# A change to a kernel

A Trainium2 kernel in Tile for eight cores. Each change is traced through the code before it is run; then its result is given, and at the end why.

## The inputs

From the reference program:

~~~python
D_MODEL = 1024
BATCH = 1
SEQ = 1024
DEPTH = 1
CHUNK = 64
EPS = 1e-6
SSD_WIDTH = D_MODEL
SSD_HEAD_DIM = 64
SSD_HEADS = SSD_WIDTH // SSD_HEAD_DIM
SSD_GROUPS = 2
SSD_STATE = 128
SSD_CONV = 4
SSD_XBC = SSD_WIDTH + 2 * SSD_GROUPS * SSD_STATE
SC_WIDTH = D_MODEL
SC_GROUPS = 16
SC_CONV = 3
MIX_WIDTH = SSD_WIDTH + SC_WIDTH
IN_SIZES = (SSD_WIDTH, SSD_XBC, SSD_HEADS, SC_WIDTH, SC_WIDTH, SC_WIDTH)
IN_COLS = SSD_WIDTH + SSD_XBC + SSD_HEADS + 3 * SC_WIDTH
FFN_HIDDEN = 2816
FFN_CONV = 3
DT_MIN = 0.001
DT_MAX = 0.1
kernel_name = "hybrid_ssd_shortconv_adaln_block"
_first_inputs = setup_float32
_narrow_inputs = setup_float32
~~~

The reference program's inputs, by name, type and shape, before any split over the cores:

~~~text
x: bfloat16 [1, 1024, 1024]
c: bfloat16 [1, 1024]
w_ada: bfloat16 [1, 1024, 6144]
b_ada: bfloat16 [1, 6144]
norm1_w: bfloat16 [1, 1024]
w_in: bfloat16 [1, 1024, 5648]
ssd_conv_w: bfloat16 [1, 4, 1536]
ssd_conv_b: bfloat16 [1, 1536]
dt_bias: bfloat16 [1, 16]
a_log: bfloat16 [1, 16]
d_skip: bfloat16 [1, 16]
ssd_norm_w: bfloat16 [1, 1024]
sc_conv_w: bfloat16 [1, 3, 1024]
sc_norm_w: bfloat16 [1, 1024]
w_out: bfloat16 [1, 2048, 1024]
norm2_w: bfloat16 [1, 1024]
w_up: bfloat16 [1, 1024, 5632]
ffn_conv_w: bfloat16 [1, 3, 5632]
ffn_conv_b: bfloat16 [1, 5632]
w_down: bfloat16 [1, 2816, 1024]
final_norm_w: bfloat16 [1024]
~~~

## The kernel

This version passes the check below.

~~~python
import itertools
from contextlib import ExitStack
import ml_dtypes
import numpy as np
import concourse.bass as bass
from concourse import mybir
from concourse.replica_groups import get_cc_xor_peer_info
BF = mybir.dt.bfloat16
F32 = mybir.dt.float32
AF = mybir.ActivationFunctionType
ALU = mybir.AluOpType
AX = mybir.AxisListType
G8 = [list(range(8))]
ALL = ("core_a", "core_b", "hbm")
EPS = 1e-6
NB = 11
RH = 66
def input_shard_spec():
    return {
        "c": (None, ALL),
        "w_ada": (None, ALL, None),
        "dt_bias": (None, ALL),
        "a_log": (None, ALL),
        "d_skip": (None, ALL),
        "sc_conv_w": (None, None, ALL),
        "sc_norm_w": (None, ALL),
        "w_down": (None, "hbm", None),
    }
def _consts():
    k = np.arange(128)
    ident = np.eye(128)
    tri = (k[:, None] <= k[None, :]).astype(np.float32)
    gt = (k[:, None] > k[None, :]).astype(np.float32)
    blk = ((k[:, None] // 64) == (k[None, :] // 64)).astype(np.float32)
    ones = np.ones((128, 128))
    return np.concatenate([ident, tri, gt, blk, ones], axis=1).astype(ml_dtypes.bfloat16)
def kernel(tc, ins, outs):
    ET = mybir.EngineType
    with tc.manual_schedule(engines={ET.PE, ET.Activation, ET.DVE, ET.SP, ET.Pool}):
        _kernel(tc, ins, outs)
def _kernel(tc, ins, outs):
    nc = tc.nc
    V, S, G, T, SP = nc.vector, nc.scalar, nc.gpsimd, nc.tensor, nc.sync
    POOL = [mybir.EngineType.Pool]
    NL = "natural_log_exp_and_others"
    with ExitStack() as es:
        cp = es.enter_context(tc.sbuf_pool(name="const", bufs=1))
        wp = es.enter_context(tc.sbuf_pool(name="wts", bufs=1))
        md = es.enter_context(tc.sbuf_pool(name="mid", bufs=1))
        wop = es.enter_context(tc.sbuf_pool(name="wout", bufs=1))
        es_early = ExitStack()
        ep = es_early.enter_context(tc.sbuf_pool(name="early", bufs=1))
        wk = es_early.enter_context(tc.sbuf_pool(name="work", bufs=1))
        ps = es.enter_context(tc.psum_pool(name="ps", bufs=1))
        def mm_ps(shape, dt=F32, name="mmp"):
            return ps.tile(shape, dt, name=name, tag="mm", bufs=3)
        def s_ps(shape, dt=F32, name="sp"):
            return ps.tile(shape, dt, name=name, tag="s", bufs=2)
        def tp_ps(shape, name="tpp"):
            return ps.tile(shape, BF, name=name, tag="tp", bufs=1)
        gates, opened = {}, {}
        def add_dep(d, ins_):
            tc.add_manual_dep(d.ins, ins_.ins.name,
                              mybir.DependencyInfo(mybir.DependencyClass.Sync, mybir.DependencyReason.DATA), reason="pace loads")
        def gated(key, ins_):
            if key in opened:
                add_dep(ins_, opened[key])
            else:
                gates.setdefault(key, []).append(ins_)
            return ins_
        def open_gate(key, ins_):
            opened.setdefault(key, ins_)
            for d in gates.pop(key, []):
                add_dep(d, ins_)
        c_t = cp.tile([128, 1], BF, name="c_t")
        S.dma_start(out=c_t[:], in_=ins["c"][0].rearrange("(p o) -> p o", o=1))
        w_ada = ins["w_ada"][0]
        wa = []
        def load_wa(q):
            t = ep.tile([128, 2048], BF, name=f"wa{q}", tag="wa", bufs=2)
            SP.dma_start(out=t[:], in_=w_ada[:, 2048 * q:2048 * (q + 1)])
            wa.append(t)
        x = ins["x"][0]
        xts = {}
        def load_x(i):
            t = ep.tile([128, 1024], BF, name=f"xt{i}")
            SP.dma_start(out=t[:], in_=x[i * 128:(i + 1) * 128, :])
            xts[i] = t
        S.preload_act_table_set(NL)
        vr = cp.tile([80, 128], BF, name="vr")
        G.dma_start(out=vr[32:80, :], in_=ins["b_ada"][0].rearrange("(k p) -> k p", p=128))
        for r0, nm in ((0, "norm1_w"), (8, "norm2_w"), (24, "ssd_norm_w")):
            G.dma_start(out=vr[r0:r0 + 8, :], in_=ins[nm][0].rearrange("(k p) -> k p", p=128))
        G.dma_start(out=vr[16:24, :], in_=ins["final_norm_w"][:].rearrange("(k p) -> k p", p=128))
        cm_d = nc.inline_tensor(_consts(), name="cmat")
        cm = cp.tile([128, 5, 128], BF, name="cm")
        load_x(0)
        load_wa(0)
        load_x(1)
        load_x(2)
        load_x(3)
        SP.dma_start(out=cm[:], in_=cm_d[:, :].rearrange("p (a f) -> p a f", a=5))
        ident, tri, gt, blk, ones = (cm[:, i, :] for i in range(5))
        dtb = cp.tile([128, 2], BF, name="dtb")
        alg = cp.tile([128, 2], BF, name="alg")
        G.dma_start(out=dtb[:], in_=ins["dt_bias"][0:1, :].to_broadcast([128, 2]))
        G.dma_start(out=alg[:], in_=ins["a_log"][0:1, :].to_broadcast([128, 2]))
        pid = SP.partition_id()
        gid = G.partition_id()
        win = ins["w_in"][0]
        def load_win(col, n, name, gate=None):
            t = ep.tile([128, 8, n + 2 if n == 64 else n], BF, name=name)
            d = SP.dma_start(out=t[:, :, 0:n], in_=win[:, bass.ds(pid * n + col, n)].rearrange("(k p) f -> p k f", p=128))
            if gate:
                gated(gate, d)
            return t
        xh = ep.tile([64, 1024], BF, name="xh")
        SP.dma_start(out=xh[:], in_=x[bass.ds(pid * 64 + 512, 64), :])
        w_bc = load_win(2048, 64, "w_bc", "mod")
        SP.dma_start(out=w_bc[:, :, 64:66], in_=win[:, bass.ds(pid * 2 + 2560, 2)].rearrange("(k p) f -> p k f", p=128))
        cb5 = cp.tile([5, 64], BF, name="cb5")
        SP.dma_start(out=cb5[0:4, :], in_=ins["ssd_conv_w"][0][:, bass.ds(pid * 64 + 1024, 64)])
        SP.dma_start(out=cb5[4:5, :], in_=ins["ssd_conv_b"][0:1, bass.ds(pid * 64 + 1024, 64)])
        w_xs = load_win(1024, 128, "w_xs")
        cr = cp.tile([9, 128], BF, name="cr")
        SP.dma_start(out=cr[0:4, :], in_=ins["ssd_conv_w"][0][:, bass.ds(pid * 128, 128)])
        SP.dma_start(out=cr[4:5, :], in_=ins["ssd_conv_b"][0:1, bass.ds(pid * 128, 128)])
        SP.dma_start(out=cr[5:8, :], in_=ins["sc_conv_w"][0])
        SP.dma_start(out=cr[8:9, :], in_=ins["sc_norm_w"][:, :])
        dsk = cp.tile([128, 1], BF, name="dsk")
        for h in range(2):
            SP.dma_start(out=dsk[h * 64:(h + 1) * 64, :], in_=ins["d_skip"][0:1, h:h + 1].to_broadcast([64, 1]))
        w_z = load_win(0, 128, "w_z")
        w_sc = load_win(3600, 128, "w_sc")
        w_sh = load_win(4624, 128, "w_sh")
        w_sb = load_win(2576, 128, "w_sb", "bc0")
        load_wa(1)
        load_wa(2)
        mk_np = np.ones((8, 128), np.float32)
        mk_np[0] = 0.0
        mk_d = nc.inline_tensor(mk_np, name="halomask")
        mk = cp.tile([128, 1], F32, name="mk")
        SP.dma_start(out=mk[:], in_=mk_d[bass.ds(pid, 1), :].rearrange("a (p o) -> (a p) o", o=1))
        xo = {}
        for h in range(2):
            t = ep.tile([RH, 1024], BF, name=f"xo{h}")
            SP.dma_start(out=t[2:RH, :], in_=x[bass.ds(pid * 64 + 512 * h, 64), :])
            if h == 0:
                SP.dma_start(out=t[0:2, :], in_=x[bass.ds((pid * 64 + 1022) % 1024, 2), :])
            else:
                SP.dma_start(out=t[0:2, :], in_=x[bass.ds(pid * 64 + 510, 2), :])
            xo[h] = t
        fr = cp.tile([88, 128], BF, name="fr")
        par = pid % 2
        wo = {}
        def load_wo(j, gate=None):
            t = wop.tile([128, 2, 1024], BF, name=f"wo{j}")
            d = SP.dma_start(out=t[:], in_=ins["w_out"][0][j * 256:(j + 1) * 256, :].rearrange("(k p) f -> p k f", p=128))
            if gate:
                gated(gate, d)
            wo[j] = t
        for j in range(8):
            load_wo(j, "bc1" if j == 4 else None)
        wug, wuv = {}, {}
        wup = ins["w_up"][0]
        def load_wu(pool, b0, nb, gate=None):
            for dct, off in ((wug, 0), (wuv, 2816)):
                t = pool.tile([128, 8, nb * 128], BF, name=f"wu{off}_{b0}")
                d = SP.dma_start(out=t[:], in_=wup[:, bass.ds(par * 1408 + off + b0 * 128, nb * 128)].rearrange("(k p) f -> p k f", p=128))
                if gate:
                    gated(gate, d)
                    gate = None
                for b in range(nb):
                    dct[b0 + b] = (t, b)
        for t in range(4):
            src = ins["ffn_conv_w"][0][t:t + 1, :] if t < 3 else ins["ffn_conv_b"][0:1, :]
            for gv in range(2):
                d = SP.dma_start(out=fr[t * 22 + gv * 11:t * 22 + gv * 11 + 11, :],
                                 in_=src[:, bass.ds(par * 1408 + gv * 2816, 1408)].rearrange("t (k p) -> (t k) p", p=128))
                if t + gv == 0:
                    gated("bc1", d)
        load_wu(wp, 0, 2)
        load_wu(wp, 2, 3, "y0")
        epst = cp.tile([128, 1], F32, name="epst")
        V.memset(epst[:], EPS)
        c_e = cp.tile([128, 1], F32, name="c_e")
        S.activation(c_e[:], c_t[:], AF.Exp, scale=-1.0)
        oe = [md.tile([128, 8, 512], BF, name=f"oe{q}") for q in range(2)]
        V.tensor_scalar(c_e[:], c_e[:], 1.0, None, op0=ALU.add)
        V.reciprocal(c_e[:], c_e[:])
        c_a = cp.tile([128, 1], BF, name="c_a")
        V.tensor_tensor(c_a[:], c_t[:], c_e[:], op=ALU.mult)
        xs_raw = wk.tile([128, 3 + 1024], BF, name="xs_raw")
        bc_raw = wk.tile([66, 3 + 1024], BF, name="bc_raw")
        t_raw = wk.tile([128, 2 + 1024], BF, name="t_raw")
        G.memset(xs_raw[:, 0:3], 0.0)
        G.memset(bc_raw[:, 0:3], 0.0)
        G.memset(t_raw[:, 0:2], 0.0)
        st_f = [wk.tile([128, 128], F32, name=f"st_f{i}") for i in range(2)]
        st_b = [wk.tile([128, 128], BF, name=f"st_b{i}") for i in range(9)]
        G.memset(st_f[0][:], 0.0)
        G.memset(st_b[0][:], 0.0)
        ysx = [wk.tile([128, 8, RH], BF, name=f"ysx{h}") for h in range(2)]
        ycx = [wk.tile([128, 8, RH], BF, name=f"ycx{h}") for h in range(2)]
        G.memset(ysx[0][:, 0, 0:2], 0.0)
        G.memset(ycx[0][:, 0, 0:2], 0.0)
        yrs = [md.tile([128, 8, RH], BF, name=f"yrs{h}") for h in range(2)]
        yrc = [md.tile([128, 8, RH], BF, name=f"yrc{h}") for h in range(2)]
        vp = V.partition_id()
        mod = cp.tile([128, 48], F32, name="mod")
        mine = {}
        every = {}
        D = [{}, {}]
        def mod_mm(q0, nq):
            nb = nq * 16
            pp = (mm_ps if q0 else s_ps)([128, nb])
            for j in range(nb):
                T.matmul(pp[:, j:j + 1], wa[q0 + j // 16][:, (j % 16) * 128:(j % 16 + 1) * 128], c_a[:], start=True, stop=True)
            mine[q0] = pp
        def mod_ag(q0, nq):
            nb = nq * 16
            m = cp.tile([128, nb], F32, name=f"mine{q0}")
            d = V.tensor_copy(m[:], mine[q0][:])
            if q0 == 0:
                open_gate("mod", d)
            ev = cp.tile([128, 8, nb], F32, name=f"every{q0}")
            with tc.collective(replica_groups=G8, shared_outs=[ev[:]], sems=1) as cc:
                cc.remote_dma_broadcast_einops(ev[:], m[:], remote_sem=cc.sems[0], repeat="R p f -> S p R f")
                cc.wait_inc(cc.sems[0], 16, acquire=[ev[:]])
            every[q0] = ev
        def mod_sum(q0, nq):
            b0, nb = q0 * 16, nq * 16
            sl = mod[:, b0:b0 + nb]
            V.tensor_reduce(sl, every[q0][:].rearrange("p r f -> p f r"), axis=AX.X, op=ALU.add)
            V.tensor_tensor(sl, sl, bada[:, b0:b0 + nb], op=ALU.add)
        hT = ep.tile([128, 8, 512], BF, name="hT")
        hTo = ep.tile([128, 8, 64], BF, name="hTo")
        hT1 = ep.tile([128, 8, 8, 64], BF, name="hT1")
        def hcol(h, k, c0=0, c1=8):
            return hT1[:, c0:c1, k, :] if h else hT[:, k, c0 * 64:c1 * 64].rearrange("p (r f) -> p r f", f=64)
        def xh_stat():
            r = wk.tile([64, 1], F32, name="rsh")
            j = wk.tile([128, 1024], BF, name="junk")
            S.activation(j[0:64, :], xh[:], AF.Square, accum_out=r[:])
            D[1]["rsh"] = r
        def xh_scale():
            r = D[1]["rsh"]
            S.activation(r[:], r[:], AF.Ln, bias=epst[0:64, :], scale=1.0 / 1024)
            S.activation(r[:], r[:], AF.Exp, scale=-0.5)
            V.tensor_scalar(xh[:], xh[:], r[:], None, op0=ALU.mult)
        def xh_trans():
            tp = ps.tile([128, 8, 64], BF, name="tph", tag="yo", bufs=1)
            for k in range(8):
                T.transpose(tp[:, k, :], xh[:, k * 128:(k + 1) * 128], ident[0:64, 0:64])
            D[1]["tph"] = tp
        def xh_mod():
            tp = D[1]["tph"]
            V.tensor_tensor(hTo[:], tp[:], a1[:].unsqueeze(2).to_broadcast([128, 8, 64]), op=ALU.mult)
            V.tensor_tensor(hTo[:], hTo[:], sh1.unsqueeze(2).to_broadcast([128, 8, 64]), op=ALU.add)
        def x_sq(h, dve, ts):
            if "rsx" not in D[h]:
                D[h]["rsx"] = wk.tile([128, 5], F32, name="rsx", bufs=2)
            r = D[h]["rsx"]
            for i in ts:
                if i == "3s":
                    xt = xts[h * 4 + 3]
                    j = wk.tile([128, 1024], BF, name="junkv")
                    S.activation(j[:, 0:512], xt[:, 0:512], AF.Square, accum_out=r[:, 3:4])
                    V.scalar_tensor_tensor(j[:, 512:1024], xt[:, 512:1024], 1.0, xt[:, 512:1024], op0=ALU.mult, op1=ALU.mult, accum_out=r[:, 4:5])
                    V.tensor_tensor(r[:, 3:4], r[:, 3:4], r[:, 4:5], op=ALU.add)
                elif i in dve:
                    j = wk.tile([128, 1024], BF, name="junkv")
                    V.scalar_tensor_tensor(j[:], xts[h * 4 + i][:], 1.0, xts[h * 4 + i][:], op0=ALU.mult, op1=ALU.mult, accum_out=r[:, i:i + 1])
                else:
                    j = wk.tile([128, 1024], BF, name="junk")
                    S.activation(j[:], xts[h * 4 + i][:], AF.Square, accum_out=r[:, i:i + 1])
        def x_rstd(h, ts):
            rs = D[h]["rsx"][:, ts[0]:ts[-1] + 1]
            S.activation(rs, rs, AF.Ln, bias=epst[:], scale=1.0 / 1024)
            S.activation(rs, rs, AF.Exp, scale=-0.5)
        def x_scale(h, ts):
            for i in ts:
                V.tensor_scalar(xts[h * 4 + i][:], xts[h * 4 + i][:], D[h]["rsx"][:, i:i + 1], None, op0=ALU.mult)
        def x_trans(h, act_ks, ks):
            for k in ks:
                tg = ("mm", "s", "mm", "yd", "mm", "s", "yo", "mm")[k] if h == 0 else "mm"
                tp = ps.tile([128, 512], BF, name="tpx", tag=tg, bufs={"mm": 3, "s": 2}.get(tg, 1))
                for i in range(4):
                    T.transpose(tp[:, i * 128:(i + 1) * 128], xts[h * 4 + i][:, k * 128:(k + 1) * 128], ident)
                o = hT[:, k, :]
                if k in act_ks:
                    S.activation(o, tp[:], AF.Identity, bias=sh1[:, k:k + 1], scale=a1[:, k:k + 1])
                else:
                    V.tensor_scalar(o, tp[:], a1[:, k:k + 1], sh1[:, k:k + 1], op0=ALU.mult, op1=ALU.add)
        def proj(wt, h, n=128, pp=None, ks=range(8)):
            pp = pp or mm_ps([n, 512])
            for k in ks:
                T.matmul(pp[:].rearrange("p (r f) -> p r f", f=64), wt[:, k, :], hcol(h, k), start=(k == 0), stop=(k == 7))
            return pp
        def diag(name, n, cols):
            t = cp.tile([n, len(cols), n], BF, name=name)
            for j, col in enumerate(cols):
                V.tensor_scalar(t[:, j, :], ident[0:n, 0:n], col, None, op0=ALU.mult)
            return t
        def conv(raw, dg, h, n=128):
            pp = mm_ps([n, 512], name="cvp")
            nt = dg.shape[1]
            for j in range(nt):
                T.matmul(pp[:], dg[:, j, :], raw[0:n, h * 512 + j:h * 512 + j + 512], start=(j == 0), stop=(j == nt - 1))
            return pp
        def a2a(parts):
            with tc.collective(replica_groups=G8, shared_outs=[dst[h][:] for _, dst, h in parts], sems=len(parts)) as cc:
                for sem, (src, dst, h) in zip(cc.sems, parts):
                    halo(src, h)
                    cc.remote_dma_broadcast_einops(dst[h][:], src[h][:], remote_sem=sem, rearrange="R p S f -> S p R f")
                for sem, (src, dst, h) in zip(cc.sems, parts):
                    cc.wait_inc(sem, 16, acquire=[dst[h][:]])
        def halo(ext, h):
            G.tensor_copy(ext[h][:, 1:8, 0:2], ext[h][:, 0:7, 64:66])
            if h == 1:
                G.tensor_copy(ext[1][:, 0, 0:2], ext[0][:, 7, 64:66])
        def flat(t):
            return t.rearrange("p c h -> p (c h)")
        def dt_mm(h):
            dps = s_ps([128, 4, 2])
            for c in range(4):
                c0 = 3 + h * 512 + c * 128
                T.matmul(dps[:, c, :], bc_raw[64:66, c0:c0 + 128], ident[64:66, 64:66], start=True, stop=True)
            v = wk.tile([128, 4, 2], F32, name="v", bufs=2)
            V.tensor_tensor(v[:], dps[:], dtb[:].unsqueeze(1).to_broadcast([128, 4, 2]), op=ALU.add)
            e = wk.tile([128, 4, 2], F32, name="e", bufs=2)
            V.scalar_tensor_tensor(e[:], v[:], -1.0, v[:], op0=ALU.mult, op1=ALU.min)
            S.activation(e[:], e[:], AF.Exp)
            S.activation(e[:], e[:], AF.Ln, bias=1.0)
            D[h]["v"], D[h]["e"] = v, e
        def dt_post(h):
            v, e = D[h]["v"], D[h]["e"]
            dt = wk.tile([128, 4, 2], F32, name="dt", bufs=2)
            V.scalar_tensor_tensor(dt[:], v[:], 0.0, e[:], op0=ALU.max, op1=ALU.add)
            a = wk.tile([128, 4, 2], F32, name="a", bufs=2)
            V.tensor_tensor(a[:], dt[:], aneg[:].unsqueeze(1).to_broadcast([128, 4, 2]), op=ALU.mult)
            ab = wk.tile([128, 4, 2], BF, name="ab", bufs=2)
            V.tensor_copy(ab[:], a[:])
            abc = wk.tile([128, 8, 128], BF, name="abc", bufs=1)
            V.tensor_copy(abc[:], flat(ab[:]).unsqueeze(2).to_broadcast([128, 8, 128]))
            ag = wk.tile([128, 8, 128], BF, name="ag", bufs=1)
            V.tensor_tensor(ag[:], abc[:], gt.unsqueeze(1).to_broadcast([128, 8, 128]), op=ALU.mult)
            D[h].update(dt=dt, ab=ab, abc=abc, ag=ag)
        def seg_a(h):
            ab, abc = D[h]["ab"], D[h]["abc"]
            dps2 = s_ps([128, 2, 8])
            T.matmul(dps2[:, 0, :], gt, flat(ab[:]), start=True, stop=True)
            T.matmul(dps2[:, 1, :], ones, flat(ab[:]), start=True, stop=True)
            dec = wk.tile([128, 2, 8], F32, name="dec", bufs=2)
            S.activation(dec[:], dps2[:], AF.Exp)
            E = []
            for hd in range(2):
                ep_ = ps.tile([128, 512], F32, name="ep_", tag="yo", bufs=1) if hd == 0 else s_ps([128, 512])
                for c in range(4):
                    T.matmul(ep_[:, c * 128:(c + 1) * 128], abc[:, 2 * c + hd, :], tri, start=True, stop=True)
                et = wk.tile([128, 512], BF, name=f"E{hd}", bufs=1)
                S.activation(et[:], ep_[:], AF.Exp)
                E.append(et)
            D[h].update(dec=dec, E=E)
        def seg_b(h):
            ag, L = D[h]["ag"], []
            for hd in range(2):
                sp_ = (mm_ps if h and hd else s_ps)([128, 4, 128])
                for c in range(4):
                    T.matmul(sp_[:, c, :], ag[:, 2 * c + hd, :], tri, start=True, stop=True)
                lt = wk.tile([128, 4, 128], BF, name=f"L{hd}", bufs=2)
                S.activation(lt[:], sp_[:], AF.Exp)
                L.append(lt)
            D[h].update(L=L)
        def bc_proj(h):
            bcp = proj(w_bc, h, 66)
            S.activation(bc_raw[:, 3 + h * 512:3 + (h + 1) * 512], bcp[:], AF.Copy)
        def xs_proj(h):
            xs_proj_mm(h)
            xs_proj_ev(h)
        def xs_proj_mm(h):
            D[h]["xsp"] = proj(w_xs, h)
        def xs_proj_ev(h):
            xsp = D[h]["xsp"]
            S.activation(xs_raw[:, 3 + h * 512:3 + (h + 1) * 512], xsp[:], AF.Copy)
        def bc_conv(h):
            D[h]["bcv"] = conv(bc_raw, dg_bc, h, 64)
        def bc_send(h):
            if "bcv" not in D[h]:
                bc_conv(h)
            cv = D[h]["bcv"]
            bcs = wk.tile([64, 512], BF, name="bcs", bufs=2)
            open_gate(f"bc{h}", S.activation(bcs[:], cv[:], AF.Silu, bias=cbc[:, 4:5]))
            rec = wk.tile([64, 8, 512], BF, name="rec")
            parts = [(rec[:], bcs[:])]
            if h == 0:
                parts.append((hT1[:].rearrange("p r k f -> p r (k f)"), hTo[:].rearrange("p k f -> p (k f)")))
            with tc.collective(replica_groups=G8, shared_outs=[p[0] for p in parts], sems=len(parts)) as cc:
                for sem, (dst, src) in zip(cc.sems, parts):
                    cc.remote_dma_broadcast_einops(dst, src, remote_sem=sem, repeat="R p f -> S p R f")
                for sem, (dst, src) in zip(cc.sems, parts):
                    cc.wait_inc(sem, 16, acquire=[dst])
            D[h]["rec"] = rec
        def bc_select(h):
            BC = wk.tile([128, 2, 512], BF, name="BC", bufs=2)
            q = D[h]["rec"][:].rearrange("p (a b) f -> p a b f", b=4)
            g2 = (vp // 4) * 2
            V.tensor_copy(BC[0:64], q[:, :, bass.ds(g2, 1), :].rearrange("p a b f -> p (a b) f"))
            V.tensor_copy(BC[64:128], q[:, :, bass.ds(g2 + 1, 1), :].rearrange("p a b f -> p (a b) f"))
            D[h]["BC"] = BC
        def xs_conv(h):
            cv = conv(xs_raw, dg_xs, h)
            D[h]["xsT"] = xsT = wk.tile([128, 512], BF, name="xsT", bufs=2)
            open_gate(f"xs{h}", S.activation(xsT[:], cv[:], AF.Silu, bias=crc[:, 4:5]))
        def z_proj(h):
            zp = proj(w_z, h)
            D[h]["zs"] = zs = wk.tile([128, 512], BF, name="zs", bufs=2)
            S.activation(zs[:], zp[:], AF.Silu)
        def xs_trans(h):
            xsT, dt = D[h]["xsT"], D[h]["dt"]
            xp = tp_ps([128, 4, 128])
            for c in range(4):
                T.transpose(xp[:, c, :], xsT[:, c * 128:(c + 1) * 128], ident)
            xdt = wk.tile([128, 8, 64], BF, name="xdt", bufs=2)
            V.tensor_tensor(xdt[:], xp[:].rearrange("p c (h f) -> p (c h) f", h=2),
                            flat(dt[:]).unsqueeze(2).to_broadcast([128, 8, 64]), op=ALU.mult)
            D[h]["xdt"] = xdt
        def xs_w(h):
            xdt, dec = D[h]["xdt"], D[h]["dec"]
            xw = wk.tile([128, 8, 64], BF, name="xw", bufs=2)
            V.tensor_tensor(xw[:], xdt[:], dec[:, 0, :].unsqueeze(2).to_broadcast([128, 8, 64]), op=ALU.mult)
            D[h]["xw"] = xw
        def cb_a(h):
            BC = D[h]["BC"]
            bp = tp_ps([128, 4, 128])
            for c in range(4):
                T.transpose(bp[:, c, :], BC[:, 0, c * 128:(c + 1) * 128], ident)
            Bs = wk.tile([128, 4, 128], BF, name="Bs", bufs=2)
            V.tensor_copy(Bs[:], bp[:])
            cbp_ = ps.tile([128, 4, 128], F32, name="cbp_", tag="yd", bufs=1)
            for c in range(4):
                T.matmul(cbp_[:, c, :], BC[:, 0, c * 128:(c + 1) * 128], BC[:, 1, c * 128:(c + 1) * 128], start=True, stop=True)
            cbm = wk.tile([128, 4, 128], BF, name="cbm")
            V.tensor_tensor(cbm[:], cbp_[:], tri.unsqueeze(1).to_broadcast([128, 4, 128]), op=ALU.mult)
            D[h]["cbm"] = cbm
            D[h]["Bs"] = Bs
        def cb_b(h):
            for hd in range(2):
                V.tensor_tensor(D[h]["L"][hd][:], D[h]["L"][hd][:], D[h]["cbm"][:], op=ALU.mult)
        def ssd_a(h):
            d = D[h]
            BC, L, Bs, xdt, xw, dec = d["BC"], d["L"], d["Bs"], d["xdt"], d["xw"], d["dec"]
            Sp = s_ps([128, 4, 128])
            for c in range(4):
                T.matmul(Sp[:, c, :], Bs[:, c, :], xw[:, 2 * c:2 * c + 2, :].rearrange("p h f -> p (h f)"), start=True, stop=True)
            yd = ps.tile([128, 512], F32, name="yd", tag="yd", bufs=1)
            T.matmul(yd[:], dg_sk[:, 0, :], d["xsT"][:], start=True, stop=False)
            for c in range(4):
                cs = slice(c * 128, (c + 1) * 128)
                for hd in range(2):
                    T.matmul(yd[hd * 64:(hd + 1) * 64, cs], xdt[:, 2 * c + hd, :], L[hd][:, c, :], start=False, stop=False)
            for c in range(4):
                gc = h * 4 + c
                cs = slice(c * 128, (c + 1) * 128)
                old, new = st_f[gc % 2], st_f[(gc + 1) % 2]
                for hd in range(2):
                    hs = slice(hd * 64, (hd + 1) * 64)
                    V.scalar_tensor_tensor(new[:, hs], old[:, hs], dec[:, 1, 2 * c + hd:2 * c + hd + 1], Sp[:, c, hs], op0=ALU.mult, op1=ALU.add)
                S.activation(st_b[gc + 1][:], new[:], AF.Copy)
            d.update(yd=yd)
        def ce(h):
            for hd in range(2):
                V.tensor_tensor(D[h]["E"][hd][:], D[h]["E"][hd][:], D[h]["BC"][:, 1, :], op=ALU.mult)
        def ssd_b(h):
            yd = D[h]["yd"]
            for c in range(4):
                cs = slice(c * 128, (c + 1) * 128)
                for hd in range(2):
                    T.matmul(yd[hd * 64:(hd + 1) * 64, cs], st_b[h * 4 + c][:, hd * 64:(hd + 1) * 64], D[h]["E"][hd][:, cs], start=False, stop=(c == 3))
        def y_out(h):
            d = D[h]
            d_ = V.tensor_tensor(ysx[h][:, :, 2:RH], d["yd"][:].rearrange("p (s f) -> p s f", s=8), d["zs"][:].rearrange("p (s f) -> p s f", s=8), op=ALU.mult)
            open_gate(f"y{h}", d_)
            a2a([(ysx, yrs, h)])
        def sc_proj(h):
            sc_proj_mm(h)
            sc_proj_ev(h)
        def sc_proj_mm(h):
            D[h]["cp"] = proj(w_sc, h)
        def sc_proj_ev(h):
            cp_ = D[h]["cp"]
            D[h]["csb"] = csb = wk.tile([128, 512], BF, name="csb")
            S.activation(csb[:], cp_[:], AF.Copy)
        def sh_proj(h):
            hp_ = proj(w_sh, h)
            V.tensor_tensor(t_raw[:, 2 + h * 512:2 + (h + 1) * 512], D[h]["csb"][:], hp_[:], op=ALU.mult)
        def sb_proj(h):
            sb_ = proj(w_sb, h)
            bsb = wk.tile([128, 512], BF, name="bsb")
            S.activation(bsb[:], sb_[:], AF.Copy)
            D[h]["bsb"] = bsb
        def sc_conv(h):
            bsb = D[h]["bsb"]
            D[h]["yc"] = yc = wk.tile([128, 512], BF, name="yc", bufs=2)
            cv = conv(t_raw, dg_sc, h)
            V.tensor_tensor(yc[:], cv[:], bsb[:], op=ALU.mult)
            D[h]["sqc"] = sq = wk.tile([128, 512], BF, name="sqc", bufs=2)
            S.activation(sq[:], yc[:], AF.Square)
        def sc_norm_a(h):
            ssp = s_ps([128, 512])
            T.matmul(ssp[:], blk, D[h]["sqc"][:], start=True, stop=True)
            rr = wk.tile([128, 512], F32, name="rr", tag="ag")
            S.activation(rr[:], ssp[:], AF.Ln, bias=epst[:], scale=1.0 / 64)
            rb = wk.tile([128, 512], BF, name="rb")
            S.activation(rb[:], rr[:], AF.Exp, scale=-0.5)
            D[h]["rb"] = rb
        def sc_norm_b(h):
            rb = D[h]["rb"]
            d_ = V.scalar_tensor_tensor(ycx[h][:, :, 2:RH], D[h]["yc"][:].rearrange("p (s f) -> p s f", s=8), crc[:, 8:9],
                                   rb[:].rearrange("p (s f) -> p s f", s=8), op0=ALU.mult, op1=ALU.mult)
            open_gate(f"c{h}", d_)
            a2a([(ycx, yrc, h)])
        wops = [None, None]
        SSK, SCK = list(range(8)), list(range(8, 16))
        def y_stat_a(h):
            sq = md.tile([128, 8, RH], BF, name="sqy")
            V.tensor_tensor(sq[:], yrs[h][:], yrs[h][:], op=ALU.mult)
            D[h]["sqy"] = sq
        def y_stat_m(h):
            sq = D[h]["sqy"]
            stp = ps.tile([128, 2, RH], F32, name="stp", tag="tp", bufs=1)
            for g in range(2):
                for r in range(4):
                    T.matmul(stp[:, g, :], ones, sq[:, g * 4 + r, :], start=(r == 0), stop=(r == 3))
            rl = md.tile([128, 2, RH], F32, name="rl")
            S.activation(rl[:], stp[:], AF.Ln, bias=epst[:], scale=1.0 / 512)
            D[h]["rg"] = rg = md.tile([128, 2, RH], BF, name="rg")
            S.activation(rg[:], rl[:], AF.Exp, scale=-0.5)
        def y_stat_b(h):
            for g in range(2):
                o = yrs[h][:, 4 * g:4 * g + 4, :]
                V.tensor_tensor(o, o, D[h]["rg"][:, g, :].unsqueeze(1).to_broadcast([128, 4, RH]), op=ALU.mult)
        def w_out_mm(h, ks, first, last, dbs):
            if first and 0 in dbs:
                wops[h] = [(mm_ps, s_ps)[h]([128, 4, RH], name="op") for _ in range(2)]
            for db in dbs:
                o = wops[h][db // 4][:, db % 4, :]
                for n, k in enumerate(ks):
                    src = yrs[h][:, k, :] if k < 8 else yrc[h][:, k - 8, :]
                    m = T.matmul(o, wo[k // 2][:, k % 2, db * 128:(db + 1) * 128], src, start=(first and n == 0 and db % 4 == 0), stop=(last and n == len(ks) - 1 and db % 4 == 3))
                    open_gate(f"w{h}", m)
        def wo_scale(ks):
            for k in ks:
                V.tensor_scalar(wo[k // 2][:, k % 2, :], wo[k // 2][:, k % 2, :], sn[:, k:k + 1], None, op0=ALU.mult)
        wps = mm_ps([128, 512])
        def warm(n, src):
            for _ in range(n):
                T.matmul(wps[:], src[:, 0:128], src[:, 0:512], start=True, stop=True)
        warm(4, xts[0])
        mod_mm(0, 1)
        warm(7, wa[0])
        vec = cp.tile([128, 80], F32, name="vec")
        vps = tp_ps([128, 80])
        T.transpose(vps[:], vr[:], ident[0:80, 0:80])
        warm(6, wa[0])
        mod_ag(0, 1)
        x_sq(0, (1,), (0, 1))
        x_rstd(0, (0, 1))
        x_scale(0, (0, 1))
        x_sq(0, (), (2,))
        x_sq(0, (), ("3s",))
        x_rstd(0, (2, 3))
        V.tensor_copy(vec[:], vps[:])
        n1, n2, fn, sn, bada = vec[:, 0:8], vec[:, 8:16], vec[:, 16:24], vec[:, 24:32], vec[:, 32:80]
        mod_sum(0, 1)
        a1 = cp.tile([128, 8], F32, name="a1")
        V.scalar_tensor_tensor(a1[:], mod[:, 8:16], 1.0, n1, op0=ALU.add, op1=ALU.mult)
        S.activation(xts[2][:, 0:512], xts[2][:, 0:512], AF.Copy, scale=D[0]["rsx"][:, 2:3])
        V.tensor_scalar(xts[2][:, 512:1024], xts[2][:, 512:1024], D[0]["rsx"][:, 2:3], None, op0=ALU.mult)
        x_scale(0, (3,))
        sh1 = mod[:, 0:8]
        aneg = cp.tile([128, 2], F32, name="aneg")
        S.activation(aneg[:], alg[:], AF.Exp)
        x_trans(0, (1, 3, 5), range(8))
        xh_stat()
        cbc = cp.tile([64, 5], F32, name="cbc")
        cbp = tp_ps([64, 5])
        T.transpose(cbp[:], cb5[:], ident[0:5, 0:5])
        V.tensor_copy(cbc[:], cbp[:])
        dg_bc = diag("dg_bc", 64, [cbc[:, j:j + 1] for j in range(4)])
        V.tensor_scalar(aneg[:], aneg[:], -1.0, None, op0=ALU.mult)
        xh_scale()
        bc_proj(0)
        xsp = proj(w_xs, 0, ks=range(4))
        dt_mm(0)
        bc_conv(0)
        xh_trans()
        xh_mod()
        D[0]["xsp"] = proj(w_xs, 0, pp=xsp, ks=range(4, 8))
        S.preload_act_table_set("silu_and_others")
        bc_send(0)
        crc = cp.tile([128, 9], F32, name="crc")
        crp = tp_ps([128, 9])
        T.transpose(crp[:], cr[:], ident[0:9, 0:9])
        V.tensor_copy(crc[:], crp[:])
        dskf = cp.tile([128, 1], F32, name="dskf")
        V.tensor_copy(dskf[:], dsk[:])
        dg_xs = diag("dg_xs", 128, [crc[:, j:j + 1] for j in range(4)])
        xs_proj_ev(0)
        dt_post(0)
        z_proj(0)
        xs_conv(0)
        S.preload_act_table_set(NL)
        seg_a(0)
        bc_select(0)
        sc_proj(0)
        cb_a(0)
        seg_b(0)
        xs_trans(0)
        xs_w(0)
        cb_b(0)
        sh_proj(0)
        dg_sk = diag("dg_sk", 128, [dskf[:]])
        ce(0)
        dg_sc = diag("dg_sc", 128, [crc[:, j:j + 1] for j in range(5, 8)])
        bc_proj(1)
        ssd_a(0)
        bc_conv(1)
        dt_mm(1)
        S.preload_act_table_set("silu_and_others")
        bc_send(1)
        sb_proj(0)
        wo_scale(range(4))
        ssd_b(0)
        xs_proj(1)
        y_out(0)
        z_proj(1)
        dt_post(1)
        wo_scale(range(4, 8))
        xs_conv(1)
        S.preload_act_table_set(NL)
        sc_conv(0)
        bc_select(1)
        sc_proj_mm(1)
        cb_a(1)
        mod_mm(1, 2)
        xs_trans(1)
        seg_a(1)
        mod_ag(1, 2)
        y_stat_a(0)
        xs_w(1)
        seg_b(1)
        sc_proj_ev(1)
        sc_norm_a(0)
        y_stat_m(0)
        cb_b(1)
        ce(1)
        sc_norm_b(0)
        sh_proj(1)
        ssd_a(1)
        sb_proj(1)
        y_stat_b(0)
        ssd_b(1)
        y_out(1)
        sc_conv(1)
        xoT = []
        for h in range(2):
            xop = ps.tile([128, 8, RH], BF, name="xop", tag=("tp", "yo")[h], bufs=1)
            for k in range(8):
                T.transpose(xop[:, k, :], xo[h][:, k * 128:(k + 1) * 128], ident[0:RH, 0:RH])
            t = md.tile([128, 8, RH], BF, name=f"xoT{h}")
            S.activation(t[:], xop[:], AF.Copy)
            xoT.append(t)
        w_out_mm(0, SSK, True, False, range(4))
        mod_sum(1, 2)
        g1, sh2, g2v = mod[:, 16:24], mod[:, 24:32], mod[:, 40:48]
        a2 = cp.tile([128, 8], F32, name="a2")
        V.scalar_tensor_tensor(a2[:], mod[:, 32:40], 1.0, n2, op0=ALU.add, op1=ALU.mult)
        y_stat_a(1)
        sc_norm_a(1)
        w_out_mm(0, SSK, True, False, range(4, 8))
        sc_norm_b(1)
        w_out_mm(0, SCK, False, True, range(4))
        y_stat_m(1)
        w_out_mm(0, SCK, False, True, range(4, 8))
        es_early.close()
        wdp = es.enter_context(tc.sbuf_pool(name="wdn", bufs=1, reuse_waits="tile"))
        lp = es.enter_context(tc.sbuf_pool(name="late", bufs=1, reuse_waits="tile"))
        load_wu(wdp, 5, 3, "c1")
        load_wu(wdp, 8, 3, "hs0")
        wd = {}
        for b0, nb in ((0, 4), (4, 4), (8, 3)):
            t = wdp.tile([128, nb, 1024], BF, name=f"wd{b0}")
            d = SP.dma_start(out=t[:], in_=ins["w_down"][0][b0 * 128:(b0 + nb) * 128, :].rearrange("(k p) f -> p k f", p=128))
            if b0 == 0:
                gated("hs1", d)
            for b in range(nb):
                wd[b0 + b] = (t, b)
        x1 = lp.tile([128, 8, 2, RH], F32, name="x1")
        hs = [lp.tile([128, 8, RH], BF, name=f"hs{h}") for h in range(2)]
        hp = [lp.tile([128, 8, RH], BF, name=f"hp{h}") for h in range(2)]
        pt = [lp.tile([128, 8, 64], BF, name=f"pt{h}") for h in range(2)]
        pr = [lp.tile([128, 8, 64], BF, name=f"pr{h}") for h in range(2)]
        def x1_evac(h, q):
            if q == 0:
                D[h]["sq2"] = lp.tile([128, 8, RH], BF, name="sq2")
            for db in range(4 * q, 4 * q + 4):
                V.scalar_tensor_tensor(x1[:, db, h, :], wops[h][q][:, db % 4, :], g1[:, db:db + 1], xoT[h][:, db, :], op0=ALU.mult, op1=ALU.add)
            qs = slice(4 * q, 4 * q + 4)
            S.activation(D[h]["sq2"][:, qs, :], x1[:, qs, h, :], AF.Square)
        def norm2_m(h):
            sq2 = D[h]["sq2"]
            sp2 = ps.tile([128, RH], F32, name="sp2", tag="tp", bufs=1)
            for k in range(8):
                T.matmul(sp2[:], ones, sq2[:, k, :], start=(k == 0), stop=(k == 7))
            D[h]["sp2"] = sp2
        def norm2_a(h):
            sp2 = D[h]["sp2"]
            r2 = lp.tile([128, RH], F32, name="r2")
            S.activation(r2[:], sp2[:], AF.Ln, bias=epst[:], scale=1.0 / 1024)
            S.activation(r2[:], r2[:], AF.Exp, scale=-0.5)
            D[h]["r2"] = r2
        def norm2_b(h, act_ks):
            r2 = D[h]["r2"]
            tmp = lp.tile([128, 8, RH], BF, name="tmp2")
            V.tensor_tensor(tmp[:], x1[:, :, h, :], r2[:].unsqueeze(1).to_broadcast([128, 8, RH]), op=ALU.mult)
            for k in range(8):
                if k in act_ks:
                    S.activation(hs[h][:, k, :], tmp[:, k, :], AF.Identity, bias=sh2[:, k:k + 1], scale=a2[:, k:k + 1])
                else:
                    d_ = V.tensor_scalar(hs[h][:, k, :], tmp[:, k, :], a2[:, k:k + 1], sh2[:, k:k + 1], op0=ALU.mult, op1=ALU.add)
            open_gate(f"hs{h}", d_)
            if h == 0:
                V.tensor_scalar(hs[0][:, :, 0:2], hs[0][:, :, 0:2], mk[:], None, op0=ALU.mult)
        def pair_send(cc, sem, dst, src, acq):
            for arm in tc.SwitchCoreId(POOL, n=128):
                p = get_cc_xor_peer_info(int(arm.logical), 1)
                cc.remote_dma(dst, src, remote_sem=sem, pid=p.peer_pid, routing_id=p.peer_routing_id, dma_engine_mask=p.peer_dma_mask)
                cc.wait_inc(sem, p.peer_dma_mask.bit_count(), acquire=[acq])
        x1_evac(0, 0)
        y_stat_b(1)
        fcv = cp.tile([128, 4, 22], F32, name="fcv")
        fp = tp_ps([128, 88], name="fp")
        T.transpose(fp[:], fr[:], ident[0:88, 0:88])
        S.activation(fcv[:].rearrange("p a f -> p (a f)"), fp[:], AF.Copy)
        x1_evac(0, 1)
        w_out_mm(1, SSK, True, False, range(8))
        norm2_m(0)
        norm2_a(0)
        norm2_b(0, (3, 5, 7))
        cc = es.enter_context(tc.collective(replica_groups=G8, shared_outs=[hp[0][:], hp[1][:], pr[0][:], pr[1][:], oe[0][:], oe[1][:]], sems=8, alternate_barrier_sems=True))
        pair_send(cc, cc.sems[0], hp[0][:], hs[0][:], hp[0][:])
        w_out_mm(1, SCK, False, True, range(8))
        x1_evac(1, 0)
        x1_evac(1, 1)
        act = lp.tile([128, NB, 4, 64], BF, name="act")
        cyc = itertools.cycle(("mm", "yd", "mm", "yo", "mm", "s", "s"))
        segs = (hs[0], hp[0], hs[1], hp[1])
        def u_ps(shape, name):
            tag = next(cyc)
            return ps.tile(shape, F32, name=name, tag=tag, bufs={"mm": 3, "s": 2}.get(tag, 1))
        class Block:
            def __init__(self, i, s0, n):
                self.i, self.s0, self.n = i, s0, n
                self.u = [u_ps([128, n, RH], "u") for _ in range(2)]
            def mm(self, ss):
                for s_ in ss:
                    for gv, dct in ((0, wug), (1, wuv)):
                        t, b = dct[self.i]
                        for k in range(8):
                            T.matmul(self.u[gv][:, s_ - self.s0, :], t[:, k, b * 128:(b + 1) * 128], segs[s_][:, k, :], start=(k == 0), stop=(k == 7))
            def post(self):
                self.t = []
                for gv in range(2):
                    col = gv * 11 + self.i
                    u = self.u[gv]
                    t = lp.tile([128, self.n, 64], BF, name=f"cv{gv}", tag=f"cv{gv}_{self.n}", bufs=6 if self.n == 2 else 4)
                    S.activation(t[:], u[:, :, 2:66], AF.Identity, bias=fcv[:, 3, col:col + 1], scale=fcv[:, 2, col:col + 1])
                    V.scalar_tensor_tensor(t[:], u[:, :, 1:65], fcv[:, 1, col:col + 1], t[:], op0=ALU.mult, op1=ALU.add)
                    V.scalar_tensor_tensor(t[:], u[:, :, 0:64], fcv[:, 0, col:col + 1], t[:], op0=ALU.mult, op1=ALU.add)
                    self.t.append(t)
            def gate(self):
                S.activation(self.t[0][:], self.t[0][:], AF.Silu)
                (V if self.i >= NB - 2 else G).tensor_tensor(act[:, self.i, self.s0:self.s0 + self.n, :], self.t[0][:], self.t[1][:], op=ALU.mult)
        def down_mm(bank, d0, nd, h, s_, ks, more=False):
            for d4 in range(nd):
                for k in ks:
                    t, b = wd[k]
                    db = d0 + d4
                    T.matmul(bank[:, d4, :], t[:, b, db * 128:(db + 1) * 128], act[:, k, 2 * h + s_, :],
                             start=(d4 == 0 and k == 0), stop=(not more and d4 == nd - 1 and k == NB - 1))
        dp = {}
        def peer_mm(h, ks, qs=(0, 1)):
            if 0 in ks and 0 in qs:
                dp[h] = [u_ps([128, 4, 64], "dp") for _ in range(2)]
            for q in qs:
                down_mm(dp[h][q], 4 * q, 4, h, 1, ks)
                if ks[-1] == NB - 1:
                    S.activation(pt[h][:, 4 * q:4 * q + 4, :], dp[h][q][:], AF.Copy)
            if ks[-1] == NB - 1 and 1 in qs:
                pair_send(cc, cc.sems[2 + h], pr[h][:], pt[h][:], pr[h][:])
        down = {}
        out_d = outs[0][0]
        def fin_mm(h, parts, ks=range(NB)):
            down.setdefault(h, [])
            if 0 in ks:
                d0 = sum(nd for _, _, nd in down[h])
                new = []
                for nd in parts:
                    new.append((u_ps([128, nd, 64], "dn"), d0, nd))
                    d0 += nd
                down[h] += new
            else:
                new = down[h]
            for t, d0, nd in new:
                down_mm(t, d0, nd, h, 0, ks, True)
        def fin_pr(h, js):
            for t, d0, nd in (down[h][j] for j in js):
                for d4 in range(nd):
                    T.matmul(t[:, d4, :], ident, pr[h][:, d0 + d4, :], start=False, stop=(d4 == nd - 1))
        dg_fn = lp.tile([128, 8, 128], BF, name="dg_fn")
        for db in range(8):
            G.tensor_scalar(dg_fn[:, db, :], ident, fn[:, db:db + 1], None, op0=ALU.mult)
        def fin_x2(h):
            x2 = lp.tile([128, 8, 64], BF, name="x2", bufs=2)
            sq3 = lp.tile([128, 8, 64], BF, name="sq3", bufs=2)
            for t, d0, nd in down[h]:
                qs = slice(d0, d0 + nd)
                for db in range(d0, d0 + nd):
                    V.scalar_tensor_tensor(x2[:, db, :], t[:, db - d0, :], g2v[:, db:db + 1], x1[:, db, h, 2:RH], op0=ALU.mult, op1=ALU.add)
                S.activation(sq3[:, qs, :], x2[:, qs, :], AF.Square)
            D[h].update(sq3=sq3, x2=x2)
        def fin_post(h):
            po = slice(64 * h, 64 * h + 64)
            fps = ps.tile([128, 1], F32, name="fps", tag="s", bufs=2)
            otp = [ps.tile([128, 4, 128], F32, name="otp", tag="tp", bufs=1), ps.tile([128, 4, 128], F32, name="otp", tag="s", bufs=2)]
            sq3, x2 = D[h]["sq3"], D[h]["x2"]
            for t, d0, nd in down[h]:
                for db in range(d0, d0 + nd):
                    T.matmul(otp[db // 4][po, db % 4, :], x2[:, db, :], dg_fn[:, db, :], start=True, stop=True)
                for db in range(d0, d0 + nd):
                    T.matmul(fps[po, :], sq3[:, db, :], ones[:, 0:1], start=(db == 0), stop=(db == 7))
            rf = lp.tile([128, 1], F32, name="rf", bufs=2)
            S.activation(rf[po, :], fps[po, :], AF.Ln, bias=epst[po, :], scale=1.0 / 1024)
            S.activation(rf[po, :], rf[po, :], AF.Exp, scale=-0.5)
            if h:
                V.tensor_scalar(oe[0][po, 0, :], otp[0][po].rearrange("p a f -> p (a f)"), rf[po, :], None, op0=ALU.mult)
            else:
                S.activation(oe[0][po, 0, :], otp[0][po].rearrange("p a f -> p (a f)"), AF.Copy, scale=rf[po, :])
            S.activation(oe[1][po, 0, :], otp[1][po].rearrange("p a f -> p (a f)"), AF.Copy, scale=rf[po, :])
        def fin_out(h):
            po = slice(64 * h, 64 * h + 64)
            sems = [cc.sems[4 + 2 * h + q] for q in range(2)]
            for arm in tc.SwitchCoreId(POOL + [mybir.EngineType.SP], n=128):
                lg = int(arm.logical)
                r = lg % 8
                for q in range(2):
                    if r:
                        p = get_cc_xor_peer_info(lg, r)
                        cc.remote_dma(oe[q][po, r, :], oe[q][po, 0, :], remote_sem=sems[q], pid=p.peer_pid, routing_id=p.peer_routing_id, dma_engine_mask=p.peer_dma_mask)
                    else:
                        n = sum(get_cc_xor_peer_info(lg + i, i).peer_dma_mask.bit_count() for i in range(1, 8))
                        cc.wait_inc(sems[q], n, acquire=[oe[q][po, 1:8, :]])
                        SP.dma_start(out=out_d[512 * h:512 * (h + 1), q * 512:(q + 1) * 512].rearrange("(r i) d -> i r d", r=8), in_=oe[q][po, :, :])
        b0 = Block(0, 0, 2)
        b0.mm((0,))
        q = [Block(i, 0, 4) for i in range(1, 3)]
        for b in q:
            b.mm((0,))
        b0.mm((1,))
        norm2_m(1)
        b0.post()
        norm2_a(1)
        for b in q:
            b.mm((1,))
        q.append(Block(3, 0, 4))
        q[2].mm((0, 1))
        norm2_b(1, (2, 5, 7))
        pair_send(cc, cc.sems[1], hp[1][:], hs[1][:], hp[1][:])
        S.preload_act_table_set("silu_and_others")
        b0.gate()
        for b in q:
            b.mm((2,))
        last = None
        for b in q:
            b.mm((3,))
            b.post()
            if last:
                last.gate()
            last = b
        for i, s0, n in [(0, 2, 2)] + [(i, 0, 4) for i in range(4, NB)]:
            b = Block(i, s0, n)
            b.mm(range(s0, s0 + n))
            b.post()
            last.gate()
            last = b
        last.gate()
        S.preload_act_table_set(NL)
        K1 = range(NB - 2)
        K2 = range(NB - 2, NB)
        peer_mm(0, K1)
        fin_mm(0, (4, 4), K1)
        peer_mm(0, K2)
        fin_mm(0, (4, 4), K2)
        peer_mm(1, range(NB), (0,))
        fin_pr(0, (0, 1))
        fin_x2(0)
        peer_mm(1, range(NB), (1,))
        fin_mm(1, (4,))
        fin_post(0)
        fin_out(0)
        fin_mm(1, (2,))
        fin_pr(1, (0,))
        fin_mm(1, (2,))
        fin_pr(1, (1, 2))
        fin_x2(1)
        fin_post(1)
        fin_out(1)
~~~

## The check

Each version is built for the chip and then run in the instruction-level simulator with its race detector on. The run must end, and the outputs must be finite and agree with the reference within bounds. A version can fail by a data race, a semaphore race, a deadlock, NaN or inf, wrong values, a read of memory that it has not written, or a refusal by the build. The simulator fills memory that was never written with NaN and refuses most reads of bytes that still belong to an earlier tile. Tile gives a tile its slot at its first write; tiles of one tag take their slots in the order in which the code first writes them, while other ready work may be reordered; a deadlock over slots is found when the kernel is built. The race detector takes semaphore waits and drains, with what follows from them, as order. Queue order serves between TensorE's matmuls and transposes, except in the row-tile case below; on another engine it does not order a compute instruction's write after an earlier compute instruction's read, whatever the distance. It also counts as data races, when nothing orders them, two engines on one PSUM bank and 32-partition quadrant, reads included; two matmuls from different row tiles of one tiling mode into one bank and quadrant; and two Pool instructions in which different Q7 cores both read or both write the same 16 partitions, the cores being counted from each operand's start partition. A wait on an engine's compute instruction covers its earlier compute instructions. Most reads of SBUF or PSUM bytes last written under another tensor's name are refused, padding included.

## Change 1, to the kernel above

~~~diff
--- before.py
+++ after.py
@@ -676,6 +676,9 @@
         g1, sh2, g2v = mod[:, 16:24], mod[:, 24:32], mod[:, 40:48]
         a2 = cp.tile([128, 8], F32, name="a2")
         V.scalar_tensor_tensor(a2[:], mod[:, 32:40], 1.0, n2, op0=ALU.add, op1=ALU.mult)
+        am = cp.tile([128, 2, 8], F32, name="am")
+        V.tensor_scalar(am[:, 0, :], a2[:], mk[:], None, op0=ALU.mult)
+        V.tensor_scalar(am[:, 1, :], sh2, mk[:], None, op0=ALU.mult)
         y_stat_a(1)
         sc_norm_a(1)
         w_out_mm(0, SSK, True, False, range(4, 8))
@@ -724,14 +727,17 @@
             r2 = D[h]["r2"]
             tmp = lp.tile([128, 8, RH], BF, name="tmp2")
             V.tensor_tensor(tmp[:], x1[:, :, h, :], r2[:].unsqueeze(1).to_broadcast([128, 8, RH]), op=ALU.mult)
+            c0 = 0
+            if h == 0:
+                c0 = 2
+                V.tensor_tensor(hs[0][:, :, 0:2], tmp[:, :, 0:2], am[:, 0, :].unsqueeze(2).to_broadcast([128, 8, 2]), op=ALU.mult)
+                V.tensor_tensor(hs[0][:, :, 0:2], hs[0][:, :, 0:2], am[:, 1, :].unsqueeze(2).to_broadcast([128, 8, 2]), op=ALU.add)
             for k in range(8):
                 if k in act_ks:
-                    S.activation(hs[h][:, k, :], tmp[:, k, :], AF.Identity, bias=sh2[:, k:k + 1], scale=a2[:, k:k + 1])
+                    S.activation(hs[h][:, k, c0:RH], tmp[:, k, c0:RH], AF.Identity, bias=sh2[:, k:k + 1], scale=a2[:, k:k + 1])
                 else:
-                    d_ = V.tensor_scalar(hs[h][:, k, :], tmp[:, k, :], a2[:, k:k + 1], sh2[:, k:k + 1], op0=ALU.mult, op1=ALU.add)
+                    d_ = V.tensor_scalar(hs[h][:, k, c0:RH], tmp[:, k, c0:RH], a2[:, k:k + 1], sh2[:, k:k + 1], op0=ALU.mult, op1=ALU.add)
             open_gate(f"hs{h}", d_)
-            if h == 0:
-                V.tensor_scalar(hs[0][:, :, 0:2], hs[0][:, :, 0:2], mk[:], None, op0=ALU.mult)
         def pair_send(cc, sem, dst, src, acq):
             for arm in tc.SwitchCoreId(POOL, n=128):
                 p = get_cc_xor_peer_info(int(arm.logical), 1)
@@ -744,8 +750,9 @@
         T.transpose(fp[:], fr[:], ident[0:88, 0:88])
         S.activation(fcv[:].rearrange("p a f -> p (a f)"), fp[:], AF.Copy)
         x1_evac(0, 1)
-        w_out_mm(1, SSK, True, False, range(8))
+        w_out_mm(1, SSK, True, False, range(6))
         norm2_m(0)
+        w_out_mm(1, SSK, False, False, (6, 7))
         norm2_a(0)
         norm2_b(0, (3, 5, 7))
         cc = es.enter_context(tc.collective(replica_groups=G8, shared_outs=[hp[0][:], hp[1][:], pr[0][:], pr[1][:], oe[0][:], oe[1][:]], sems=8, alternate_barrier_sems=True))
@@ -754,10 +761,10 @@
         x1_evac(1, 0)
         x1_evac(1, 1)
         act = lp.tile([128, NB, 4, 64], BF, name="act")
-        cyc = itertools.cycle(("mm", "yd", "mm", "yo", "mm", "s", "s"))
+        cyc = [itertools.cycle(("mm", "yd", "mm", "yo", "mm", "s", "s", "tp"))]
         segs = (hs[0], hp[0], hs[1], hp[1])
         def u_ps(shape, name):
-            tag = next(cyc)
+            tag = next(cyc[0])
             return ps.tile(shape, F32, name=name, tag=tag, bufs={"mm": 3, "s": 2}.get(tag, 1))
         class Block:
             def __init__(self, i, s0, n):
@@ -869,13 +876,13 @@
             b.mm((0,))
         b0.mm((1,))
         norm2_m(1)
-        b0.post()
         norm2_a(1)
         for b in q:
             b.mm((1,))
         q.append(Block(3, 0, 4))
         q[2].mm((0, 1))
         norm2_b(1, (2, 5, 7))
+        b0.post()
         pair_send(cc, cc.sems[1], hp[1][:], hs[1][:], hp[1][:])
         S.preload_act_table_set("silu_and_others")
         b0.gate()
@@ -896,6 +903,7 @@
             last = b
         last.gate()
         S.preload_act_table_set(NL)
+        cyc[0] = itertools.cycle(("mm", "yd", "mm", "yo", "mm", "s", "mm", "yd", "mm"))
         K1 = range(NB - 2)
         K2 = range(NB - 2, NB)
         peer_mm(0, K1)
~~~

### Trace

1. Hunks, in order.
 - `am`, a const-pool fp32 tile [128, 2, 8] (64 B per partition), is filled by two VectorE products with `mk`.
 - `norm2_b` builds `hs[0][:, :, 0:2]` from `tmp` and `am`. For h=0 the per-k writes narrow to columns 2:66, and the late mask is removed.
 - `w_out_mm(1, SSK, ...)` is split into dbs 0-5 and 6-7 around `norm2_m(0)`.
 - `cyc` becomes a one-element list and gains "tp" as an eighth tag.
 - `b0.post()` moves behind `norm2_b(1)`.
 - `cyc[0]` is replaced by a nine-tag cycle before the down projection.

2. `am` operands. `a2` is written by the line just above, and `sh2 = mod[:, 24:32]` comes from `mod_sum(1, 2)`, which covers mod columns 16:48. `mk` is the SBUF tile [128, 1] loaded by `SP.dma_start(out=mk[:], ...)`; the removed line already used it as a VectorE scalar. Both products are SBUF, fp32, single-source. They write disjoint halves of `am`, 8 floats each, and all 16 floats are written before `norm2_b(0)`. Space: wts about 20 KiB, mid 25, wout 32, early 50, work 60 and const about 8 come to roughly 195 KiB against about 208 usable. The 64 B fits.

3. `norm2_b(0)`, coverage. Does every byte of `hs[0]` get written? Columns 0:2 of all eight k come from two `V.tensor_tensor` calls. Columns 2:66 come from ACT for k = 3, 5, 7 and from VectorE for k = 0, 1, 2, 4, 6. 2 + 64 = 66 = RH. For h=1, `c0 = 0`, so full rows are written as before.

4. `norm2_b(0)`, values. The old form was (tmp*a2 + sh2)*mk. The new form is tmp*(a2*mk) + sh2*mk. With mk = 0 both give 0; with mk = 1 they differ only by one bf16 rounding between multiply and add, on two halo columns. The broadcast `[128, 8, 2]` matches `tmp[:, :, 0:2]`. A bf16 tensor against an fp32 broadcast is a form `xh_mod` also uses. Both SBUF inputs start at partition 0, so the two-quadrant hazard of the VectorE page of the Trainium skill is absent.

5. `norm2_b(0)`, order. The second halo op reads what the first wrote, in place and on the same engine. The Trainium skill warns that the pipeline drain does not make a same-engine read after write safe. These are ordinary tile accesses, so Tile records the RAW edge and emits the wait. ACT and VectorE touch disjoint columns. `pair_send` and the matmuls read `hs[0]` through the tile, so they depend on both engines' writes. The removed mask was the last VectorE write; no wait was attached to it by hand. `open_gate("hs0", d_)` still receives the k=6 instruction.

6. The split of `w_out_mm`. `wops[1]` is created when `first and 0 in dbs`, in the first call. The start flag requires `db % 4 == 0`: db 0 and db 4, both in range(6). For dbs 6 and 7 the flag was False already, so `first=False` changes nothing. Is the bit state right for them? The db 4 start clears the whole bank's bits; columns of db 6 (132:198) and db 7 are untouched until their k=0 matmul, which overwrites, and k=1..7 add. `norm2_m(0)` between them writes bank "tp", a different one, so its start cannot clear these bits. The SCK call adds on top with no start.

7. `norm2_m(0)` earlier on PE. It needs `sq2` from `x1_evac(0, 1)`, issued before, and the "tp" slot, freed by the ACT copy of `fp` into `fcv`. Neither waits on dbs 6-7. The next `sq2` tile is written in `x1_evac(1, 0)`, after this reader.

8. Tag cycle, first trip. b0: mm, yd. Block 1: mm, yo. Block 2: mm, s. Block 3: s, tp. Banks: mm 3, s 2, yd, yo, tp, so all eight are in use. Since `b0.post` now comes later, b0 keeps mm and yd longer; does anything need them meanwhile? Blocks 1 and 2 take the other two mm slots and Block 3 takes none. The s slots are released by `x1_evac(1, 0)` and `x1_evac(1, 1)`, issued earlier on VectorE.

9. Block 3's "tp" against `sp2` of `norm2_m(1)`. Program order is `norm2_m(1)`, `norm2_a(1)` (the ACT Ln reads `sp2`), then `q[2].mm((0, 1))`. The slot wait is on that ACT read, which depends on `norm2_m(1)`, already ahead on PE, and, for the slot of `r2`, on the VectorE read in `norm2_b(0)`, also issued earlier. No cycle. A [128, 4, 66] fp32 tile is 1056 B, under one 2 KiB bank.

10. Moved `b0.post()`. `norm2_b(1)` needs `r2` and `x1`, not Block 0, so VectorE and ACT reach the post. `pair_send` for `hp[1]` needs only `hs[1]`. The post still precedes `b0.gate()` and the Silu table load; its ACT function is Identity with the same operands. Block (0, 2, 2) is the next user of mm and yd and comes far later, with waits on the post's readers. ACT and VectorE read one u bank in turn: the VectorE op takes the `t` ACT wrote.

11. Middle and last trips. Twelve blocks draw 24 tags, exactly three turns. Block (0, 2, 2): mm, yd; Block 4: mm, yo; Block 5: mm, s; Block 6: s, tp; 7: mm, yd; 8: mm, yo; 9: mm, s; 10: s, tp. Each block's post is issued before the next block's matmuls, so every previous holder's readers precede the reuse in program order.

12. New cycle. `dp[0]`: mm, yd. `down[0]`: mm, yo. `dp[1]`: mm, s. `fin_mm(1, (4,))`: mm. The two `(2,)` parts: yd, mm. Nine draws, nine tags. The fourth mm, `down[1][0]`, takes the slot of `dp[0][0]`, whose ACT copies to `pt[0]` precede it. The fifth takes one freed by `fin_x2(0)` or the `pt[1]` copy. The second yd follows the copy of `dp[0][1]`.

13. "s" and "tp" in the tail. s order is `dp[1][1]` (written in `peer_mm(1, ..., (1,))`), then `fps`, then `otp[1]`. `fin_post(0)` writes `fps` in its first part, `otp[1]` in its second. `otp[1]` needs one s slot back, and the ACT copy of `dp[1][1]` precedes `fin_post(0)` without depending on it. `otp[0]` in tp waits for Block 10's post. Would interleaved K1/K2 groups share a bank? mm, yd, mm, yo are four separate banks, so starts at k=0 do not clear one another.

14. Weighing. No unordered access, missing byte, slot cycle or wrong flag turned up. The riskiest new access is the "tp" bank shared by `sp2` and Block 3; it is closed by `norm2_a(1)` standing before `q[2].mm((0, 1))`. The forecast is that the check passes, the remaining doubt lying in unseen slot handling by the builder.

Verdict before the run: it passes the check (chance of passing: 92 in 100).

### Result

The version passed the check.

## Why change 1 passed

A near version deadlocked:

~~~text
concourse.bass_interp.DeadlockException: Deadlock detected!
Tile otp_3596 (needed by I-3605, InstMatmult from kernel.py::847) is waiting for a slot of tag 's' of pool 'ps' (bufs=2); all of that tag's slots are held by dn_3549, fps_3594.
If the tiles on a line above must be live at the same time, raise bufs= for their tag or give some of them another tag.
Core 0, ins I-3606, InstMatmult from kernel.py::847 deadlocked waiting for instruction I-3605, InstMatmult from kernel.py::847 to start in instruction I-3606
Core 0, ins I-3607, InstMatmult from kernel.py::847 deadlocked waiting for instruction I-3606, InstMatmult from kernel.py::847 to start in instruction I-3607
[cut]
~~~

From that version to this one:

~~~diff
--- before.py
+++ after.py
@@ -762,8 +762,8 @@
         x1_evac(1, 1)
         act = lp.tile([128, NB, 4, 64], BF, name="act")
-        cyc = itertools.cycle(("mm", "yd", "mm", "yo", "mm", "s", "s", "tp"))
+        cyc = [itertools.cycle(("mm", "yd", "mm", "yo", "mm", "s", "s", "tp"))]
         segs = (hs[0], hp[0], hs[1], hp[1])
         def u_ps(shape, name):
-            tag = next(cyc)
+            tag = next(cyc[0])
             return ps.tile(shape, F32, name=name, tag=tag, bufs={"mm": 3, "s": 2}.get(tag, 1))
         class Block:
@@ -904,4 +904,5 @@
         last.gate()
         S.preload_act_table_set(NL)
+        cyc[0] = itertools.cycle(("mm", "yd", "mm", "yo", "mm", "s", "mm", "yd", "mm"))
         K1 = range(NB - 2)
         K2 = range(NB - 2, NB)
~~~

The tightest place is tag `s` in `fin_post(0)`: `fps` and `otp[1]` both take it, and it has two slots. `fps` stays held while `otp[1]` is first written, because the loop over `down[h]` ends the `fps` group (`stop=(db == 7)`) only in its second part, after the `otp[1]` matmuls. So no other `s` tile may need to outlive `fin_post(0)`.

The line `cyc[0] = itertools.cycle(("mm", "yd", "mm", "yo", "mm", "s", "mm", "yd", "mm"))` ensures that. Its only `s` draw is the sixth, `dp[1][1]`, which the `pt[1]` copy frees. The seventh, `down[1][0]`, gets `mm`.

In the near version the eight-tag cycle ran on. The twelve blocks draw 24 tags, three whole turns, so the tail starts at `mm` and the seventh draw, from `fin_mm(1, (4,))`, is the second `s`. That tile, the only `dn` tile drawn on tag `s` and so `dn_3549`, is freed only by `fin_x2(1)`, behind `fin_post(0)`. `fps_3594` takes the other slot, and `otp_3596` waits for ever, as the message says. The rule, a tile waits until a slot of its tag is released, comes from the message; the draw order comes from the code.

On a chip. No chip run of this version is shown, and a pass in the simulator leaves that open.

The trace in hindsight. The forecast was right. Steps 12 and 13 decided it: the nine draws recount correctly, and step 13 finds the slot of `s` that `otp[1]` needs, freed by the copy of `dp[1][1]`.

Step 14 misplaces the risk: "The riskiest new access is the "tp" bank". The near version has the same eight-tag cycle with `tp`, and its message names tag `s`, held by `dn_3549` and `fps_3594`; the deciding line is the new tail cycle.

The pass settles step 14's doubt about slot handling for this build.

To carry over. When a cycle of PSUM tags changes length, recount the draws up to the tail and see which tag each long-lived tile gets; a tile that outlives a stage must leave that stage's fixed tags enough slots.
